# A change to a kernel

A Trainium2 kernel in Tile. Each change is traced through the code before it is run; then its result is given, and at the end why.

## The inputs

From the reference program:

~~~python
D_MODEL = 1024
BATCH = 1
SEQ = 512
DEPTH = 2
DEC_BATCH = 8
DEC_SEQ = 4
PAST_LEN = 4096
PAGE_SIZE = 128
N_MIXERS = 2
N_LRU_LAYERS = (DEPTH + 1) // 2
N_SG_LAYERS = DEPTH // 2
D_RNN = 3 * D_MODEL // 2
N_LRU_HEADS = 16
LRU_BLOCK = D_RNN // N_LRU_HEADS
CONV_W = 4
LRU_C = 8.0
CHUNK = 128
D_SG = 3 * D_MODEL // 2
N_SG_GROUPS = 16
SG_GROUP = D_SG // N_SG_GROUPS
D_FF = 4 * D_MODEL
EPS = 1e-6
kernel_name = "hawk_gmlp_interleaved_decoder_step"
_drawn_inputs = setup_inputs
def setup_inputs(seed: int = 0) -> dict:
    key = jax.random.key(seed)
    ks = iter(jax.random.split(key, 40))
    f32 = jnp.float32
    def nrm(shape, s):
        return jax.random.normal(next(ks), shape, f32) * s
    D = D_MODEL
    NL, NC, H, BS, G = N_LRU_LAYERS, N_SG_LAYERS, N_LRU_HEADS, LRU_BLOCK, N_SG_GROUPS
    a0 = jax.random.uniform(next(ks), (NL, D_RNN), f32, 0.9, 0.999)
    p = a0 ** (1.0 / LRU_C)
    return {
        "x_prompt": nrm((BATCH, SEQ, D), 1.0),
        "x_sample": nrm((DEC_BATCH, DEC_SEQ, D), 1.0),
        "c_prompt": nrm((BATCH, D), 1.0),
        "c_sample": nrm((DEC_BATCH, D), 1.0),
        "state_lru_h": nrm((NL, DEC_BATCH, D_RNN), 0.5),
        "state_lru_conv": nrm((NL, DEC_BATCH, CONV_W - 1, D_RNN), 1.0),
        "ada_w": nrm((DEPTH, D, 6 * D), 0.5 * D ** -0.5),
        "ada_b": nrm((DEPTH, 6 * D), 0.02),
        "norm_g": 1.0 + nrm((DEPTH, 4, D), 0.05),
        "lru_w_in": nrm((NL, D, 2 * D_RNN), D ** -0.5),
        "lru_conv_w": nrm((NL, CONV_W, D_RNN), CONV_W ** -0.5),
        "lru_conv_b": nrm((NL, D_RNN), 0.02),
        "lru_wa": nrm((NL, H, BS, BS), BS ** -0.5),
        "lru_ba": nrm((NL, H, BS), 0.02),
        "lru_wx": nrm((NL, H, BS, BS), BS ** -0.5),
        "lru_bx": nrm((NL, H, BS), 0.02),
        "lru_lambda": jnp.log(p) - jnp.log1p(-p),
        "lru_w_out": nrm((NL, D_RNN, D), D_RNN ** -0.5),
        "sg_w_in": nrm((NC, D, 2 * D_SG), D ** -0.5),
        "sg_b_in": nrm((NC, 2 * D_SG), 0.02),
        "sg_ln_g": 1.0 + nrm((NC, D_SG), 0.05),
        "sg_ln_b": nrm((NC, D_SG), 0.02),
        "sg_ws": nrm((NC, G, CHUNK, CHUNK), CHUNK ** -0.5),
        "sg_bs": 1.0 + nrm((NC, G, CHUNK), 0.1),
        "sg_w_out": nrm((NC, D_SG, D), D_SG ** -0.5),
        "mlp_w_up": nrm((DEPTH, D, D_FF), D ** -0.5),
        "mlp_w_down": nrm((DEPTH, D_FF, D), D_FF ** -0.5),
    }
def setup_inputs(seed=0):
    import zlib
    import numpy as np
    out = dict(_drawn_inputs(seed))
    spreads = {}
    factors = {'lru_ba': 8.0, 'lru_bx': 7.392, 'sg_b_in': 2.737, 'sg_ln_b': 2.839}
    for name, (base, spread) in spreads.items():
        noise = np.random.default_rng([zlib.crc32(name.encode()), seed]).standard_normal(out[name].shape)
        drawn = base * np.exp(spread * noise) if base else spread * noise
        out[name] = __import__('jax').numpy.asarray(drawn.astype(out[name].dtype))
    for name, factor in factors.items():
        out[name] = (out[name] * factor).astype(out[name].dtype)
    return out
~~~

## The kernel

This version passes the check below. Parts that the changes do not touch are left out, as marked.

~~~python
from contextlib import ExitStack
import concourse.bass as bass
import concourse.tile as tile
from concourse import mybir
from concourse.masks import make_identity
from concourse._compat import with_exitstack
F32 = mybir.dt.float32
F32R = mybir.dt.float32r
I32 = mybir.dt.int32
AF = mybir.ActivationFunctionType
ALU = mybir.AluOpType
PSUM = bass.MemoryType.PSUM
P = 128
D = 1024
KD = D // P
SEQ = 512
# ... lines 17 to 19 left out
T = SEQ + NSMP
HW = T // 2
HS = (slice(0, HW), slice(HW, T))
# ... lines 23 to 28 left out
XBW = 3 + SEQ + NS * 7
# ... lines 30 to 34 left out
PAIRS = ((0, 0), (0, 1), (1, 0), (1, 1), (1, 2), (2, 1), (2, 2))
def f32(ap):
    return ap.bitcast(F32)
class Clock:
    def __init__(self):
        self.now, self.tasks, self.forced = 0.0, [], 0
    def add(self, gen, delay=0):
        t = [self.now + delay, gen]
        self.tasks.append(t)
        return t
    def step(self, t):
        d = next(t[1], None)
        if d is None:
            t[1] = None
            self.tasks.remove(t)
        else:
            t[0] = self.now + d
    def tick(self, n=1):
        self.now += n
        for t in list(self.tasks):
            while t[1] is not None and t[0] <= self.now:
                self.step(t)
    def drain(self, *ts):
        self.forced += 1
        for t in ts:
            while t[1] is not None:
                self.step(t)
        self.forced -= 1
@with_exitstack
def trunk_kernel(
# ... lines 65 to 67 left out
    sg_w_in, sg_b_in, sg_ln_g, sg_ln_b, sg_ws, sg_bs, sg_w_out, mlp_w_up, mlp_w_down,
    y_prompt, y_sample, h_prompt, conv_prompt, h_sample, conv_sample, v_sample,
):
    nc = tc.nc
    V = nc.vector
    A = nc.scalar
    uid = [0]
    def nm(s):
        uid[0] += 1
        return f"{s}_{uid[0]}"
    const = ctx.enter_context(tc.tile_pool(name="const", bufs=1))
    wpool = ctx.enter_context(tc.tile_pool(name="wpool", bufs=16))
    accp = ctx.enter_context(tc.tile_pool(name="accp", bufs=3, space=PSUM))
    auxp = ctx.enter_context(tc.tile_pool(name="auxp", bufs=2, space=PSUM))
    gpool = ctx.enter_context(tc.tile_pool(name="gpool", bufs=26))
    bpool = ctx.enter_context(tc.tile_pool(name="bpool", bufs=2))
    def slot(name, dt=F32):
        return gpool.tile([P, SLOT], dt, tag="s", name=nm(name))
    def acc():
        return accp.tile([P, 2, 512], F32, tag="acc", name=nm("acc"))
    def aux():
        return auxp.tile([P, 512], F32, tag="aux", name=nm("aux"))
# ... lines 90 to 97 stand in the diff
    ones = const.tile([P, 32], F32, name="ones")
    V.memset(ones, 1.0 / 32)
    dmean = const.tile([P, P], F32, name="dmean")
    V.memset(dmean, 1.0 / D)
    sel4 = const.tile([P, 32], F32, name="sel4")
    V.tensor_tensor(sel4, ident[:, 0:32], ident[:, 32:64], op=ALU.add)
    V.tensor_tensor(sel4, sel4, ident[:, 64:96], op=ALU.add)
    V.tensor_tensor(sel4, sel4, ident[:, 96:128], op=ALU.add)
    epsc = const.tile([P, 1], F32, name="epsc")
    V.memset(epsc, EPS)
    warm = const.tile([P, 1], F32, name="warm")
    X = const.tile([P, KD, T], F32, name="X")
    HH = const.tile([P, KD, T], F32R, name="HH")
    HL = const.tile([P, KD, T], F32R, name="HL")
    HSM = const.tile([P, KD, NSMP], F32, name="HSM")
    MIX = const.tile([P, KD, T], F32, name="MIX")
    R = const.tile([P, T], F32, name="R")
    MOD = [const.tile([P, NMOD, KD, 9], F32, name=f"MOD{l}") for l in range(2)]
    AM = [[MOD[l][:, i] for i in (1, 2, 4, 5)] for l in range(2)]
    VEC = const.tile([P, KR, V_N], F32, name="VEC")
    wv_in, wv_out = lru_w_in[0], lru_w_out[0]
    class Unit:
        spare = False
        def __init__(self, pos, src, kn, cols):
            self.pos, self.src, self.kn, self.cols = pos, src, kn, cols
            kb = min(kn, 1024 // cols)
            while kn % kb:
                kb -= 1
            self.kb, self.n = kb, kb * cols
            self.npc = (kn // kb) * -(-self.n // 512)
            self.done, self.views, self.gen, self.raws = 0, [], None, []
        def dma(self, upto=None):
            for k0 in range(len(self.raws) * self.kb, self.kn if upto is None else upto, self.kb):
                raw = wtile("raw")
                nc.sync.dma_start(raw[:, 0:self.n].rearrange("p (k n) -> p k n", k=self.kb),
                                  self.src[k0 * P:(k0 + self.kb) * P, :].rearrange("(k p) n -> p k n", p=P))
                self.raws.append(raw)
        def pieces(self):
            for raw in self.raws:
                if not self.spare:
                    hi, lo = wtile("hi", F32R), wtile("lo", F32R)
                for c in range(0, self.n, 512):
# ... lines 140 to 144 left out
                    for k in range(0, st, self.cols):
                        self.views.append((h_[:, k:k + self.cols], l_[:, k:k + self.cols]))
                    A.copy(h_, raw[:, c:c + st])
                    V.tensor_tensor(l_, raw[:, c:c + st], f32(h_), op=ALU.subtract)
                    yield
        def piece(self):
            if self.gen is None:
                self.gen = self.pieces()
            next(self.gen)
            self.done += 1
            return self.done == self.npc
        def lhs(self, j):
            return [(hi[:, j * P:(j + 1) * P], lo[:, j * P:(j + 1) * P]) for hi, lo in self.views]
# ... lines 158 to 160 left out
    class Gates(Unit):
        def __init__(self, pos, w, s):
            self.pos, self.w, self.s = pos, w, s
            self.kb, self.cols, self.n, self.npc = 7, P, 7 * P, 2
            self.done, self.views, self.gen = 0, [], None
        def dma(self):
            raw = wtile("graw")
            nc.gpsimd.memset(raw[:, 0:7 * P], 0.0)
            for j in range(4):
                for kt in range(3):
                    r0, r1_ = max(96 * j, 128 * kt), min(96 * j + 96, 128 * kt + 128)
                    if r0 >= r1_:
                        continue
                    c = KT_PB[kt] * P + 96 * j - KT_M0[kt] * P
                    nc.sync.dma_start(raw[r0 - 128 * kt:r1_ - 128 * kt, c:c + 96],
                                      self.w[0, 4 * self.s + j, r0 - 96 * j:r1_ - 96 * j, :])
            self.raws = [raw]
    class Stream:
        LD, LS = 180, 80
        def __init__(self):
            self.us, self.ix, self.nd, self.ns = [], {}, 0, 0
        def put(self, key, u):
            self.ix[key] = len(self.us)
            self.us.append(u)
        def dma_to(self, i):
            while self.nd <= i:
                self.us[self.nd].dma()
                self.nd += 1
        def split_to(self, i):
            while self.ns <= i:
# ... lines 191 to 201 left out
        def dma_task(self):
            while self.nd < len(self.us):
                w = self.us[self.nd].pos - self.LD - clk.now
# ... lines 205 to 208 left out
        def split_task(self):
            while self.ns < len(self.us):
                u = self.us[self.ns]
                w = u.pos - self.LS + u.done * (self.LS - 12) / u.npc - clk.now
# ... lines 213 to 219 left out
    pos = [0]
    def plan():
        def block(name, w, k0, kn, c0, cols, at, ticks):
            st.put(name, Unit(at, w[k0 * P:(k0 + kn) * P, c0:c0 + cols], kn, cols))
# ... lines 224 to 228 left out
        def gates(s, at):
            for i, w in enumerate((lru_wa, lru_wx)):
# ... lines 231 to 259 left out
        p = mlp_plan(0, p + 288)
        wi, wo = sg_w_in[0], sg_w_out[0]
        for c in range(3):
            block(("su", c), wi, 0, KD, c * 256, 256, p + 48 * c, 0)
        p += 288
        for c in range(6):
            p = block(("sv", c), wi, 0, KD, DR + c * 256, 256, p, 96)
        for c in range(3, 6):
            p = block(("su", c), wi, 0, KD, c * 256, 256, p, 96)
        for c in range(2):
            p = block(("so", c), wo, 0, 6, c * 512, 512, p, 144)
        for c in range(2):
            block(("f", 1, c), wo, 6, 6, c * 512, 512, p + 72 * c, 0)
        mlp_plan(1, p + 288)
    plan()
    def mm3(ps, lhs, rhs, halves, ks=None, col=None):
        n = len(lhs)
        ks = range(n) if ks is None else ks
        for i in ks:
            for a, b in ((0, 0), (0, 1), (1, 0)):
                for h in halves:
# ... lines 281 to 316 stand in the diff
                nc.tensor.matmul(self.ps[:, 0:HW], dmean, p[:, 0:HW], start=True, stop=True)
                return
            n = SEQ - HW
            for j, c0, c1 in ((0, 0, P), (1, 0, P), (1, P, n)):
                nc.tensor.matmul(self.ps[0:c1 - c0, j:j + 1], p[:, c0:c1], dmean[:, 0:1], start=True, stop=True)
            for g in range(4):
                nc.tensor.matmul(self.ps[32 * g:32 * g + 32, 2:3], p[:, n:HW], dmean[:, 0:1], start=True, stop=True,
                                 tile_position=(0, 32 * g))
        def wait(self):
            while self.task[1] is not None:
                if clk.forced:
                    clk.drain(self.task)
                else:
                    yield 2
        def rstd(self, out):
            rstd(out, self.ps[:, 0:HW])
    def rstd(out, ms):
        t_ = slot("rs")[:, 0:HW]
        A.activation(out, ms, AF.Abs_reciprocal_sqrt, bias=epsc)
        A.activation(t_, out, AF.Square)
        V.scalar_tensor_tensor(t_, ms, EPS, t_, op0=ALU.add, op1=ALU.mult)
# ... lines 338 to 340 left out
        V.tensor_tensor(tmp, out, out, op=ALU.mult)
        V.scalar_tensor_tensor(tmp, tmp, -0.5, v, op0=ALU.mult, op1=ALU.mult)
        V.scalar_tensor_tensor(out, tmp, 1.5, out, op0=ALU.add, op1=ALU.mult)
    def smp(ap):
        return ap.rearrange("p k (s t) -> p k s t", t=TS)
    def smp_mod(m):
        n = m.shape[1]
        return m[:, :, 1:9].rearrange("p k (s o) -> p k s o", o=1).to_broadcast([P, n, NS, TS])
    def half_cols(h):
        return (0, HW) if h == 0 else (HW, SEQ)
    def smp_split(k0, k1):
        A.copy(HH[:, k0:k1, SEQ:T], HSM[:, k0:k1])
        V.tensor_tensor(HL[:, k0:k1, SEQ:T], HSM[:, k0:k1], f32(HH[:, k0:k1, SEQ:T]), op=ALU.subtract)
    def smp_scale(Am, k0, k1):
        n = k1 - k0
        w3 = HSM[:, k0:k1]
        V.tensor_tensor(smp(w3), smp(X[:, k0:k1, SEQ:T]), smp_mod(Am[:, k0:k1]), op=ALU.mult)
        V.tensor_tensor(w3, w3, R[:, None, SEQ:T].to_broadcast([P, n, NSMP]), op=ALU.mult)
    def smp_shift(sh, k0, k1):
        V.tensor_tensor(smp(HSM[:, k0:k1]), smp(HSM[:, k0:k1]), smp_mod(sh[:, k0:k1]), op=ALU.add)
    def scale(Am, k, c0, c1):
        wv = MIX[:, k, c0:c1]
        V.scalar_tensor_tensor(wv, X[:, k, c0:c1], Am[:, k, 0:1], R[:, c0:c1], op0=ALU.mult, op1=ALU.mult)
    def shift_split(sh, k, c0, c1):
        wv = MIX[:, k, c0:c1]
        A.activation(HH[:, k, c0:c1], wv, AF.Identity, bias=sh[:, k, 0:1])
        V.scalar_tensor_tensor(HL[:, k, c0:c1], wv, sh[:, k, 0:1], f32(HH[:, k, c0:c1]),
                               op0=ALU.add, op1=ALU.subtract)
    def ada_half_dma(sec, half, ts=None, n=4):
        ts = [] if ts is None else ts
        for k in range(2 * len(ts), 2 * (len(ts) + n), 2):
            t_ = wtile("ada")
            nc.sync.dma_start(t_.rearrange("p (a n) -> p a n", a=2),
                              ada_w[0, k * P:(k + 2) * P, sec * D + half * 512:sec * D + half * 512 + 512]
                              .rearrange("(a p) n -> p a n", p=P))
            ts.append(t_)
        return ts
    crow = wtile("crow")
# ... lines 379 to 381 left out
    r1 = wtile("r1")[0:20, :]
    nc.sync.dma_start(r1[0:8, :], norm_g.rearrange("l j d -> (l j) d"))
    nc.sync.dma_start(r1[8:20, :], ada_b.rearrange("l (j d) -> (l j) d", d=D))
    xsr = wtile("xsr")[0:NSMP, :]
# ... lines 386 to 388 left out
    def x_dma(i):
        xrow.append(wtile("xrow").rearrange("p (i n) -> p i n", i=4))
# ... lines 391 to 402 left out
    def load_vec():
        r2t.extend(wtile("r2") for _ in range(2))
        for i in range(2):
            r2, c0, c1 = r2t[i], i * 768, (i + 1) * 768
            for r, n, src in ((V_ST, 24, state_lru_conv[0].rearrange("s j d -> (s j) d")),
# ... lines 408 to 411 left out
                nc.gpsimd.dma_start(r2[r:r + n, 0:768], src[:, c0:c1])
    def vec_layout():
        for i in range(2):
            px = aux()
            for k in range(6):
                nc.tensor.transpose(px[:, k * V_N:(k + 1) * V_N], r2t[i][0:V_N, k * P:(k + 1) * P],
                                    ident[0:V_N, 0:V_N])
            V.tensor_copy(VEC[:, 6 * i:6 * i + 6, :], px[:, 0:6 * V_N].rearrange("p (k s) -> p k s", s=V_N))
    xfill = slot("fill")[:, 0:512]
    V.memset(xfill, 0.0)
    def fill(n):
        if n:
            psf = aux()
            for _ in range(n):
# ... lines 426 to 428 left out
    def x_layout(k):
        for j in range(2):
            px = aux()
            for i in range(4):
                nc.tensor.transpose(px[:, i * P:(i + 1) * P], xrow[k // 2][:, i, j * P:(j + 1) * P], ident)
            (V.tensor_copy if j else A.copy)(X[:, k + j, 0:SEQ], px)
    def x_sq(k):
        A.activation(MIX[:, k, 0:SEQ], X[:, k, 0:SEQ], AF.Square)
# ... lines 437 to 439 left out
    for i in range(2):
        cth, ci = slot("cth")[0:9, 0:512], cr[:, i * 512:(i + 1) * 512]
        A.activation(cth, ci, AF.Tanh, scale=0.5)
        V.tensor_scalar(cth, cth, 0.5, 0.5, op0=ALU.mult, op1=ALU.add)
        V.tensor_tensor(ci, ci, cth, op=ALU.mult)
    A.activation(warm[0:9], cth[:, 0:1], AF.Abs_reciprocal_sqrt)
    psc = aux()
    for k in range(KD):
        nc.tensor.transpose(psc[:, k * 16:k * 16 + 9], cr[:, k * P:(k + 1) * P], ident[0:9, 0:9])
    V.tensor_copy(scT[:, :, 0:9], psc[:, 0:P].rearrange("p (k s) -> p k s", s=16)[:, :, 0:9])
    def xs_layout():
        px = aux()
        for k in range(KD):
            nc.tensor.transpose(px[:, k * NSMP:(k + 1) * NSMP], xsr[:, k * P:(k + 1) * P], ident[0:NSMP, 0:NSMP])
        V.tensor_copy(X[:, :, SEQ:T], px[:, 0:KD * NSMP].rearrange("p (k s) -> p k s", s=NSMP))
    G1 = const.tile([P, KD, 20], F32, name="G1")
    def g1_layout():
        px = aux()
        for k in range(KD):
            nc.tensor.transpose(px[:, k * 20:(k + 1) * 20], r1[:, k * P:(k + 1) * P], ident[0:20, 0:20])
        V.tensor_copy(G1, px[:, 0:KD * 20].rearrange("p (k s) -> p k s", s=20))
    def ada_add(l, sec, kk, nq, src):
        b = G1[:, kk:kk + nq, 8 + 6 * l + sec:9 + 6 * l + sec]
        V.tensor_tensor(MOD[l][:, sec, kk:kk + nq, :], src, b.to_broadcast([P, nq, 9]), op=ALU.add)
    def ada_derive(l, idx, k0=0, k1=KD):
        g = G1[:, k0:k1, 4 * l + idx:4 * l + idx + 1].to_broadcast([P, k1 - k0, 9])
        am = AM[l][idx][:, k0:k1]
        V.scalar_tensor_tensor(am, am, 1.0 if idx % 2 == 0 else 0.0, g, op0=ALU.add, op1=ALU.mult)
        V.tensor_scalar(am, am, -0.5, None, op0=ALU.mult)
    def ada_mm(ps, ts, ks):
        for k in ks:
            for g in range(4):
                c = (k % 2) * 512 + g * P
                nc.tensor.matmul(ps[32 * g:32 * g + 32, 0:P], scT[:, k, :], ts[k // 2][:, c:c + P],
                                 start=(k == 0), stop=(k == KD - 1), tile_position=(0, 32 * g))
    def ada_half(sec, half, ts, ps=None):
        if ps is None:
# ... lines 477 to 479 left out
        A.copy(raw[:, 0:P], ps[:, 0:P])
        pt = aux()
        nc.tensor.transpose(pt[:, 0:P], raw[:, 0:P], ident)
        ada_add(0, sec, 4 * half, 4, pt[:, 0:P].rearrange("p (g s) -> p g s", g=4)[:, :, 0:9])
    def ada_gen(jobs, every):
        def load(l, blk, k):
            ts_ = [wtile("ada") for _ in range(2)]
# ... lines 487 to 491 left out
        nxt = load(*steps[0])
        yield every
        for i, (l, blk, k) in enumerate(steps):
            ts_, nxt = nxt, load(*steps[i + 1]) if i + 1 < len(steps) else None
            if k == 0:
                ps = aux()
            for g in range(4):
                nc.tensor.matmul(
                    ps[32 * g:32 * g + 32, :], scT[:, k, :], ts_[g // 2][:, (g % 2) * 512:(g % 2) * 512 + 512],
                    start=(k == 0), stop=(k == KD - 1), tile_position=(0, 32 * g))
# ... lines 502 to 505 left out
            A.copy(raw[:, 0:512], ps)
            yield 12
            pt = aux()
            for q in range(4):
                nc.tensor.transpose(pt[:, q * P:(q + 1) * P], raw[:, q * P:(q + 1) * P], ident)
            ptv = pt.rearrange("p (q g s) -> p q g s", q=4, g=4)
            for g in range(4):
                c = blk * 2048 + g * 512
                ada_add(l, c // D, (c % D) // P, 4, ptv[:, :, g, 0:9])
            for idx in ((0,), (1,), (2, 3))[blk]:
                ada_derive(l, idx)
            yield every - 12
    class Chain:
        def __init__(self, l, idx, S, h, nxt):
            self.l, self.idx, self.S, self.h, self.nxt = l, idx, S, h, nxt
            self.k = 0
            self.task = clk.add(self.run())
        def need(self, k):
            clk.forced += 1
            while self.k <= k and self.task[1] is not None:
                clk.step(self.task)
            clk.forced -= 1
        def run(self):
            h, Gm, nxt = self.h, AM[self.l][self.idx], self.nxt
            Rh = R[:, HS[h]]
            c0, c1 = half_cols(h)
            yield from self.S.wait()
            self.S.rstd(Rh)
            yield 14
            if h == 1:
                w = slot("us")
                w3 = w[:, 0:KD * NSMP].rearrange("p (k s) -> p k s", k=KD)
                V.tensor_tensor(w3, MIX[:, :, SEQ:T], R[:, None, SEQ:T].to_broadcast([P, KD, NSMP]), op=ALU.mult)
                V.tensor_tensor(smp(w3), smp(w3), smp_mod(Gm), op=ALU.mult)
                V.tensor_tensor(X[:, :, SEQ:T], X[:, :, SEQ:T], w3, op=ALU.add)
                yield 8
            S2 = None if nxt is None else Stat()
            for k in range(0, KD, 2):
                wv = MIX[:, k:k + 2, c0:c1]
                V.tensor_tensor(wv, wv, R[:, None, c0:c1].to_broadcast([P, 2, c1 - c0]), op=ALU.mult)
                for j in range(k, k + 2):
                    V.scalar_tensor_tensor(X[:, j, c0:c1], MIX[:, j, c0:c1], Gm[:, j, 0:1], X[:, j, c0:c1],
                                           op0=ALU.mult, op1=ALU.add)
                if S2 is not None:
                    S2.add2(X[:, k:k + 2, HS[h]], MIX[:, k:k + 2, HS[h]])
                yield 4
            if nxt is None:
# ... lines 553 to 557 left out
            Am, sh = AM[nxt[0]][nxt[1]], MOD[nxt[0]][:, 3 * (nxt[1] // 2)]
# ... lines 559 to 563 left out
            for k in range(0, KD, 2):
                wv = MIX[:, k:k + 2, c0:c1]
                for j in range(k, k + 2):
                    scale(Am, j, c0, c1)
                    shift_split(sh, j, c0, c1)
                self.k += 2
                yield 40
    def first_sweeps(key, chains, evac):
        for h in range(2):
            for grp in ((0, 1, 2, 3), (4, 5)):
                lhs = [st.get(key(m // 2)).lhs(m % 2) for m in grp]
                ps = [acc() for _ in range(len(grp) // 2)]
                for k in range(KD):
                    chains[h].need(k)
                    for i in range(len(grp)):
                        for a in (0, 1):
                            mm(ps[i // 2][:, i % 2, 0:HW], lhs[i][k][a], HH[:, k, HS[h]], k + a == 0, False)
                for i, m in enumerate(grp):
                    for k in range(KD):
                        mm(ps[i // 2][:, i % 2, 0:HW], lhs[i][k][0], HL[:, k, HS[h]], False, k == KD - 1)
                    if i % 2:
                        for j in range(2):
                            evac(m - 1 + j, ps[i // 2][:, j, 0:HW], h)
    def mix_add(m, ps, first):
        mv = MIX[:, m].rearrange("p (h n) -> p h n", h=2)
        if first:
            A.copy(mv, ps[:, :, 0:HW])
        else:
# ... lines 592 to 598 stand in the diff
            mm3(ps, lhs(m), rhs, (0, 1))
            mix_add(m, ps, False)
            for h in range(2):
                S[h].add(MIX[:, m, HS[h]])
        if rows:
            rows.add(both)
# ... lines 605 to 610 stand in the diff
                        mm3(ps[i // 2], lhs(m), rhs, (h,), ks=ks, col=i % 2)
                        if i % 2 and ks is parts[-1]:
                            mv = MIX[:, m - 1:m + 1, HS[h]]
                            V.tensor_tensor(mv, mv, ps[i // 2][:, :, 0:HW], op=ALU.add)
                            S[h].add2(mv, slot("sq")[:, 0:T].rearrange("p (j n) -> p j n", j=2))
                            if rows and h == 1:
                                rows.add((m - 1, m))
            if rows and h == 1:
                rows.finish(S[1])
            else:
                chains.append(Chain(l, idx, S[h], h, nxt))
        return chains
    class LastRows:
        TT = ((HW, HW + P), (HW + P, SEQ))
        def __init__(self, Gm):
            self.Gm = Gm
            self.rows = [wtile("fr") for _ in self.TT] + [slot("fs")]
        def add(self, ms):
            m = ms[0]
            for j in ms:
# ... lines 631 to 686 stand in the diff
                g = k % 4
                nc.tensor.matmul(pst[32 * g:32 * g + 32, h, 0:HW], ones, MIX[:, k, HS[h]],
                                 start=(k < 4), stop=(k >= 4), tile_position=(0, 32 * g))
    sh0, A0 = MOD[0][:, 0], AM[0][0]
    def hin_scaled(k0, k1):
        ada_derive(0, 0, k0, k1)
        V.tensor_tensor(smp(HSM[:, k0:k1]), smp(X[:, k0:k1, SEQ:T]), smp_mod(A0[:, k0:k1]), op=ALU.mult)
        smp_split(k0, k1)
        for k in range(k0, k1):
            A.activation(HH[:, k, 0:SEQ], X[:, k, 0:SEQ], AF.Identity, scale=A0[:, k, 0:1])
            V.scalar_tensor_tensor(HL[:, k, 0:SEQ], X[:, k, 0:SEQ], A0[:, k, 0:1], f32(HH[:, k, 0:SEQ]),
                                   op0=ALU.mult, op1=ALU.subtract)
    def hin_full(k0, k1):
        w3 = HSM[:, k0:k1]
        V.tensor_tensor(w3, w3, R[:, None, SEQ:T].to_broadcast([P, k1 - k0, NSMP]), op=ALU.mult)
        smp_shift(sh0, k0, k1)
        smp_split(k0, k1)
        for k in range(k0, k1):
            scale(A0, k, 0, SEQ)
            shift_split(sh0, k, 0, SEQ)
    K0, K1 = range(4), range(4, KD)
# ... lines 708 to 723 left out
    V.tensor_tensor(MIX[:, :, SEQ:T], X[:, :, SEQ:T], X[:, :, SEQ:T], op=ALU.mult)
    accs = [acc() for _ in range(3)]
    def g0_mm(m, k):
        hi, lo = (u0, u0, u1)[m].views[k]
        s = slice(P * (m % 2), P * (m % 2) + P)
        for i, (w, r) in enumerate(((hi, HH), (hi, HL), (lo, HH))):
            for h in (0, 1):
                mm(accs[m][:, h, 0:HW], w[:, s], r[:, k, HS[h]], k == 0 and i == 0, k == KD - 1 and i == 2)
# ... lines 732 to 750 left out
    sq = slot("p0")[:, 0:T].rearrange("p (h n) -> p h n", h=2)
    def sums(h):
        pst = aux()
        for k in range(KD):
            g = k % 4
            nc.tensor.matmul(pst[32 * g:32 * g + 32, 0:HW], ones, MIX[:, k, HS[h]],
                             start=(k < 4), stop=(k >= 4), tile_position=(0, 32 * g))
        A.copy(sq[:, h], pst[:, 0:HW])
    def mean_rstd(h):
        pst = aux()
        nc.tensor.matmul(pst[:, 0:HW], dmean, sq[:, h], start=True, stop=True)
        rstd(R[:, HS[h]], pst[:, 0:HW])
    gts, xbs, xcs, xhs, xls, yhs, yls = {}, {}, {}, {}, {}, {}, {}
    ux0 = st.us[st.ix["x", 0, 0]:][:2]
    ux0[0].spare = True
    for m in range(3):
# ... lines 767 to 773 left out
        V.tensor_tensor(gts[m][:, 0:T].rearrange("p (h n) -> p h n", h=2), accs[m][:, :, 0:HW],
                        R.rearrange("p (h n) -> p h n", h=2), op=ALU.mult)
        if m == 0:
            for _ in range(4):
# ... lines 778 to 785 left out
    x0 = [ux0[0].lhs(0), ux0[0].lhs(1), ux0[1].lhs(0)]
    LC = const.tile([P, KR, 4], F32, name="LC")
    def lru_consts():
        lw = slot("lw")
        def lc(i):
            return lw[:, i * KR:(i + 1) * KR]
# ... lines 792 to 797 left out
        V.tensor_tensor(z, z, lam, op=ALU.min)
        yield 1
        V.tensor_scalar(z, z, -87.0, None, op0=ALU.max)
        V.tensor_scalar(kf, z, 1.4426950408889634, 12582912.0, op0=ALU.mult, op1=ALU.add)
# ... lines 802 to 811 left out
        V.tensor_scalar(kf, kf, 127.0, 8388608.0, op0=ALU.add, op1=ALU.mult)
# ... lines 813 to 815 left out
        V.tensor_tensor(w_, pp, f32(lwi), op=ALU.mult)
        yield 2
        V.tensor_scalar(q_, w_, 2.0, None, op0=ALU.add)
        V.reciprocal(q_, q_)
        yield 2
        V.tensor_tensor(q_, q_, w_, op=ALU.mult)
        V.tensor_tensor(q2, q_, q_, op=ALU.mult)
# ... lines 823 to 829 left out
        V.scalar_tensor_tensor(pp, pp, 2.0, q_, op0=ALU.mult, op1=ALU.mult)
        V.tensor_scalar(z, lam, -1.0, 0.0, op0=ALU.mult, op1=ALU.max)
        yield 2
        V.tensor_tensor(pp, pp, z, op=ALU.add)
# ... lines 834 to 838 left out
    def xb_evac(m, ps):
        xb = xbs[m] = slot("xb")
        xs = xb[:, XS0:XBW].rearrange("p (s c) -> p s c", c=7)
        V.memset(xb[:, 0:3], 0.0)
        V.tensor_copy(xs[:, :, 0:3], VEC[:, m, V_ST:V_ST + 24].rearrange("p (s c) -> p s c", c=3))
        n = SEQ - HW
        A.copy(xb[:, 3:3 + HW], ps[:, 0, 0:HW])
        A.copy(xb[:, 3 + HW:XS0], ps[:, 1, 0:n])
        A.copy(xs[:, :, 3:7], ps[:, 1, n:HW].rearrange("p (s c) -> p s c", c=4))
        convs.append(clk.add(conv(m), 4))
    def conv(m):
# ... lines 850 to 861 left out
        xs = xb[:, XS0:XBW].rearrange("p (s c) -> p s c", c=7)
        V.scalar_tensor_tensor(xc[:, SEQ:T].rearrange("p (s c) -> p s c", c=4), xs[:, :, 3:7], w3,
# ... lines 864 to 866 left out
        xhs[m], xls[m] = slot("xh", F32R), slot("xl", F32R)
        A.copy(xhs[m][:, 0:T], xc[:, 0:T])
        yield 6
        V.tensor_tensor(xls[m][:, 0:T], xc[:, 0:T], f32(xhs[m][:, 0:T]), op=ALU.subtract)
        V.tensor_copy(CST[:, m, 0:3], xb[:, SEQ:SEQ + 3])
        V.tensor_copy(CST[:, m, 3:27].rearrange("p (s c) -> p s c", c=3), xs[:, :, 4:7])
    def g_evac(m, ps):
        gts[m] = slot("gt")
        A.activation(gts[m][:, 0:T].rearrange("p (h n) -> p h n", h=2), ps[:, :, 0:HW], AF.Gelu_apprx_tanh)
    def g_copy(m, ps):
        gts[m] = slot("gt")
        A.copy(gts[m][:, 0:T].rearrange("p (h n) -> p h n", h=2), ps[:, :, 0:HW])
    def branch(name, s, evac):
        for i, ms in ((0, (0, 1)), (1, (2,))):
            u = st.get((name, s, i))
            for j, mt in enumerate(ms):
                ps = acc()
                mm3(ps, u.lhs(j), hin_rhs, (0, 1))
                evac(3 * s + mt, ps)
    ths = {}
    def gates(s):
        clk.drain(*convs)
# ... lines 889 to 902 stand in the diff
    def chain(s, with_y=True):
        ms = range(3 * s, 3 * s + 3)
        av, tv = {}, {}
        for m in ms:
            av[m], tv[m] = (MIX[:, m], MIX[:, 3 + m]) if s == 0 else (slot("a"), slot("a2"))
            thr, thi, c2 = ths[0, m], ths[1, m], LC[:, m, 2:3]
            A.activation(av[m][:, 0:T], thr[:, 0:T], AF.Exp, scale=c2, bias=c2)
            A.activation(tv[m][:, 0:T], thr[:, 0:T], AF.Tanh, scale=c2, bias=c2)
            V.scalar_tensor_tensor(thi[:, 0:T], thi[:, 0:T], 1.0, xcs.pop(m)[:, 0:T], op0=ALU.add, op1=ALU.mult)
            yield 10
        for m in ms:
            thr = ths[0, m]
            A.activation(thr[:, 0:T], av[m][:, 0:T], AF.Square)
            V.scalar_tensor_tensor(thr[:, 0:T], thr[:, 0:T], 1.0, tv.pop(m)[:, 0:T], op0=ALU.add, op1=ALU.mult)
            yield 4
        for m in ms:
            thr = ths[0, m]
            A.activation(thr[:, 0:T], thr[:, 0:T], AF.Sqrt, scale=-1.0)
            yield 4
        for m in ms:
            mu, b, a = ths.pop((0, m)), ths.pop((1, m)), av[m]
# ... lines 924 to 940 left out
    def y_split(m, yh, yl):
        g = gts.pop(m)
        yhs[m], yls[m] = yh, yl
        A.copy(yh[:, 0:T], g[:, 0:T])
# ... lines 945 to 950 left out
    def wout(s, cs):
        rhs = [(yhs[m], yls[m]) for m in range(3 * s, 3 * s + 3)]
        for c in cs:
            u = st.get(("w", s, c))
            for j in range(2):
                ps = acc()
                mm3(ps, u.lhs(j), rhs, (0, 1))
                mix_add(2 * c + j, ps, s == 0)
    accs = [acc() for _ in range(3)]
    for m in range(3):
        mm3(accs[m], x0[m], hin_rhs, (0, 1), ks=K0)
# ... lines 962 to 971 left out
    for m in range(3):
        mm3(accs[m], x0[m], hin_rhs, (0, 1), ks=K1)
        xb_evac(m, accs[m])
    t_ada = clk.add(ada_gen([(0, 1), (0, 2)], 85))
    def g0_shift():
        pa = aux()
        for u, c0 in zip(ug0, (0, 256)):
            for k in range(KD):
                g = k % 4
                nc.tensor.matmul(pa[32 * g:32 * g + 32, c0:c0 + u.cols], scP[:, k, :], u.raw_of(k),
                                 start=(k < 4), stop=(k >= 4), tile_position=(0, 32 * g))
        w = slot("gsh")
        A.copy(w[:, 0:384], pa[:, 0:384])
# ... lines 985 to 1000 left out
    clk.drain(t_lc, t_g0)
# ... lines 1002 to 1005 left out
    clk.drain(t_c0)
# ... lines 1007 to 1009 left out
    clk.drain(t_y)
    wout(0, range(4))
    branch("x", 2, xb_evac)
    clk.drain(t_c1, clk.add(y_task(1)))
# ... lines 1014 to 1018 left out
    clk.drain(t_c2)
# ... lines 1020 to 1023 left out
    clk.drain(t_c3, t_ada, t_y)
# ... lines 1025 to 1029 left out
    def singles(ms, n):
        return [((a, b), (range(n),)) for a, b in zip(ms[::2], ms[1::2])]
    def state_out():
        for (src, n, outs) in ((HST, 9, ((0, 1, h_prompt.rearrange("l s d -> (l s) d")),
# ... lines 1034 to 1036 left out
            for b in range(3):
                pt = aux()
                for q in range(4):
                    nc.tensor.transpose(pt[0:n, q * P:(q + 1) * P], src[:, 4 * b + q, :], ident)
                o = slot("st")
                V.tensor_copy(o[0:n, 0:512], pt[0:n, :])
                for lo_, hi_, dst in outs:
                    nc.gpsimd.dma_start(dst[:, b * 512:(b + 1) * 512], o[lo_:hi_, 0:512])
                yield 30
    def final6(i, rhs, groups_a, l, idx, nxt):
        return final_proj(lambda m: st.get(("f", i, m // 4)).lhs(m % 4), rhs, (),
                          (groups_a, singles(range(8), 6)), l, idx, nxt)
    chains = final6(0, rhs, [(range(6), (range(3), range(3, 6))), ((6, 7), (range(6),))], 0, 1, (0, 2))
    def mlp(l, nxt, chains, tasks):
        for q in range(4):
            hh, hl = [None] * 8, [None] * 8
            def evac(m, ps, h=None):
                if hh[m] is None:
                    hl[m] = slot("hl", F32R)
                    hh[m] = slot("hh", F32R)
                w = slot("hf")
                if h is None:
                    dl, dh, dw = [t_[:, 0:T].rearrange("p (h n) -> p h n", h=2) for t_ in (hl[m], hh[m], w)]
                else:
                    dl, dh, dw = hl[m][:, HS[h]], hh[m][:, HS[h]], w[:, HS[h]]
                A.activation(dw, ps, AF.Relu)
                A.activation(dw, dw, AF.Square)
                A.copy(dh, dw)
                V.tensor_tensor(dl, dw, f32(dh), op=ALU.subtract)
            if q == 0:
                first_sweeps(lambda c: ("u", l, 0, c), chains, evac)
                for t in tasks:
                    clk.add(t)
            for c in range(3 if q == 0 else 0, 4):
                u = st.get(("u", l, q, c))
                for j in range(2):
                    ps = acc()
                    mm3(ps, u.lhs(j), hin_rhs, (0, 1))
                    evac(2 * c + j, ps[:, :, 0:HW])
            rhs = list(zip(hh, hl))
            if q == 3:
                return final_proj(lambda m: st.get(("d", l, 3, m // 2)).lhs(m % 2), rhs, (0, 1),
                                  (singles(range(2, 8), 8),) * 2, l, 3, nxt)
            for c in range(4):
                u = st.get(("d", l, q, c))
                for j in range(2):
                    ps = acc()
                    mm3(ps, u.lhs(j), rhs, (0, 1))
                    mix_add(2 * c + j, ps, q == 0)
    sg = {}
    def sg_prepare():
# ... lines 1088 to 1097 left out
        for b in range(2):
            wr = wtile("ws").rearrange("p (g s) -> p g s", g=8)
            nc.sync.dma_start(wr, sg_ws[0, 8 * b:8 * b + 8].rearrange("g t s -> t g s"))
            nc.gpsimd.affine_select(wr, wr, [[0, 8], [-1, P]], ALU.is_ge, 0.0, base=0, channel_multiplier=1)
            wrs.append(wr)
# ... lines 1103 to 1106 left out
        for b in range(2):
            L = wtile("lnl")[0:32, 0:768]
# ... lines 1109 to 1115 left out
            Ls.append(L)
# ... lines 1117 to 1122 left out
        for b in range(4):
            wr = wrs[b // 2]
            if b % 2 == 0:
                V.tensor_reduce(W1[:, 4 * b:4 * b + 8, 0], wr, axis=mybir.AxisListType.X, op=ALU.add)
                wt = wtile("wT")
            pt = aux()
            for q in range(4):
                nc.tensor.transpose(pt[:, q * P:(q + 1) * P], wr[:, 4 * (b % 2) + q, :], ident)
# ... lines 1131 to 1160 left out
    def spatial_gate(chains):
        vp, us = {}, {}
        vs = []
# ... lines 1164 to 1166 left out
        def u_evac(m, ps, h=None):
# ... lines 1168 to 1183 left out
        def vsmp(c, u, bt):
            pa = aux()
# ... lines 1186 to 1219 left out
        clk.drain(*vts, t_prep)
# ... lines 1221 to 1301 left out
        clk.drain(t_mix)
# ... lines 1303 to 1311 left out
        for c in range(2):
            u = st.get(("so", c))
            for j in range(4):
# ... lines 1315 to 1317 left out
                if m == 6:
                    clk.drain(t_back)
                mix_add(m, ps, True)
        clk.drain(t_back)
# ... lines 1322 to 1325 left out
        for c0, c1 in ((0, P), (P, 2 * P), (2 * P, HW)):
# ... lines 1327 to 1338 left out
    clk.drain(*[t for t in clk.tasks])
# ... lines 1340 to 1345 left out
def kernel(**inputs):
# ... lines 1347 to 1353 left out
    for name in _INS:
        a = _np.ascontiguousarray(inputs[name])
        arrays[f"in_{name}_dram"] = a
        args.append(nc.dram_tensor(f"in_{name}_dram", a.shape, _mybir.dt.from_np(a.dtype), kind="ExternalInput").ap())
    for i, (shape, dtype) in enumerate(_OUTS):
        dt = _mybir.dt.from_np(_np.dtype(dtype))
        args.append(nc.dram_tensor(f"out_{i}_dram", shape, dt, kind="ExternalOutput").ap())
# ... lines 1361 to 1364 left out
~~~

## The check

Each version is built for the chip and then run in the instruction-level simulator with its race detector on. The run must end, and the outputs must be finite and agree with the reference within bounds. A version can fail by a data race, a semaphore race, a deadlock, NaN or inf, wrong values, a read of memory that it has not written, or a refusal by the build. The simulator fills memory that was never written with NaN and refuses most reads of bytes that still belong to an earlier tile. Tile gives a tile its slot at its first write; tiles of one tag take their slots in the order in which the code first writes them, while other ready work may be reordered; a deadlock over slots is found when the kernel is built. The race detector takes semaphore waits and drains, with what follows from them, as order. Queue order serves between TensorE's matmuls and transposes, except in the row-tile case below; on another engine it does not order a compute instruction's write after an earlier compute instruction's read, whatever the distance. It also counts as data races, when nothing orders them, two engines on one PSUM bank and 32-partition quadrant, reads included; two matmuls from different row tiles of one tiling mode into one bank and quadrant; and two Pool instructions in which different Q7 cores both read or both write the same 16 partitions, the cores being counted from each operand's start partition. A wait on an engine's compute instruction covers its earlier compute instructions. Most reads of SBUF or PSUM bytes last written under another tensor's name are refused, padding included.

## Change 1, to the kernel above

~~~diff
--- before.py
+++ after.py
@@ -90,8 +90,8 @@
     def wtile(name, dt=F32):
         return wpool.tile([P, 1024], dt, tag="w", name=nm(name))
     clk = Clock()
-    def mm(out, lhsT, rhs, start, stop):
-        nc.tensor.matmul(out, lhsT, rhs, start=start, stop=stop)
+    def mm(out, lhsT, rhs, start, stop, pos=None):
+        nc.tensor.matmul(out, lhsT, rhs, start=start, stop=stop, tile_position=pos)
         clk.tick()
     ident = const.tile([P, P], F32, name="ident")
     make_identity(nc, ident)
@@ -281,36 +281,42 @@
                     mm(ps[:, h if col is None else col, 0:HW], lhs[i][a], rhs[i][b][:, HS[h]],
                        i == 0 and a + b == 0, i == n - 1 and a == 1)
     hin_rhs = [(HH[:, k], HL[:, k]) for k in range(KD)]
+    SN, RX = 2, 7
     class Stat:
-        def __init__(self, rows=False):
-            self.q, self.ps, self.n, self.rows = [], None, 0, rows
+        def __init__(self, rows=False, n=4):
+            self.q, self.ps, self.n, self.rows, self.np = [], None, 0, rows, n
             self.task = clk.add(self.pump())
-        def sq(self):
-            if self.n % 2 == 0:
-                self.cur = slot("sq")
-            return self.cur[:, (self.n % 2) * HW:(self.n % 2 + 1) * HW]
         def add(self, src, delay=6):
-            q = self.sq()
-            A.activation(q, src, AF.Square)
-            self.push(q, delay)
+            i = self.n % 2
+            if i == 0:
+                self.cur = slot("sq")[:, 0:T].rearrange("p (j n) -> p j n", j=2)
+            A.activation(self.cur[:, i], src, AF.Square)
+            self.n += 1
+            if i:
+                self.push(self.cur, delay)
         def add2(self, src, q, delay=6):
             A.activation(q, src, AF.Square)
-            self.push(q[:, 0], delay)
-            self.push(q[:, 1], delay)
+            self.n += 2
+            self.push(q, delay)
         def push(self, q, delay):
-            self.q.append((clk.now + delay, q))
-            self.n += 1
+            if self.np < 4 and 2 < self.n <= 2 * (5 - self.np):
+                V.tensor_tensor(self.q[0][1], self.q[0][1], q, op=ALU.add)
+            else:
+                self.q.append((clk.now + delay, q))
         def pump(self):
-            for i in range(2):
-                while not clk.forced and (len(self.q) < 4 * i + 4 or self.q[4 * i + 3][0] > clk.now):
+            for i in range(0, self.np, 2):
+                j = min(i + 1, self.np - 1)
+                while not clk.forced and (len(self.q) <= j or self.q[j][0] > clk.now):
                     yield 2
                 if i == 0:
                     pa = aux()
-                for g in range(4):
-                    nc.tensor.matmul(pa[32 * g:32 * g + 32, 0:HW], ones, self.q[4 * i + g][1],
-                                     start=(i == 0), stop=(i == 1), tile_position=(0, 32 * g))
+                for g in range(2 * (j - i + 1)):
+                    nc.tensor.matmul(pa[32 * g:32 * g + 32, 0:HW], ones, self.q[i + g // 2][1][:, g % 2],
+                                     start=(i == 0), stop=(i + 2 + g // 2 >= self.np), tile_position=(0, 32 * g))
             p = slot("pt")
             A.copy(p[:, 0:HW], pa[:, 0:HW])
+            if self.rows:
+                self.hook()
             yield 10
             self.ps = aux()
             if not self.rows:
@@ -592,7 +598,7 @@
             V.tensor_tensor(mv, mv, ps[:, :, 0:HW], op=ALU.add)
     def final_proj(lhs, rhs, both, groups, l, idx, nxt):
         A.activation(warm, epsc, AF.Abs_reciprocal_sqrt)
-        S = [Stat(), Stat(nxt is None)]
+        S = [Stat(n=SN), Stat(nxt is None, SN)]
         rows = LastRows(AM[l][idx]) if nxt is None else None
         for m in both:
             ps = acc()
@@ -605,6 +611,16 @@
         chains = []
         for h in range(2):
             for grp, parts in groups[h]:
+                if rows and h == 1 and grp[-1] == RX:
+                    rows.residual()
+                if rows and h == 1 and grp[-1] == KD - 1:
+                    for j, m in enumerate(grp):
+                        ps = acc()
+                        mm3(ps, lhs(m), rhs, (1,), col=0)
+                        V.tensor_tensor(MIX[:, m, HS[1]], MIX[:, m, HS[1]], ps[:, 0, 0:HW], op=ALU.add)
+                        S[1].add(MIX[:, m, HS[1]])
+                        rows.finish_tile(j)
+                    break
                 ps = [acc() for _ in range(len(grp) // 2)]
                 for ks in parts:
                     for i, m in enumerate(grp):
@@ -631,56 +647,69 @@
                 A.activation(MIX[:, j, HW:SEQ], MIX[:, j, HW:SEQ], AF.Identity, scale=self.Gm[:, j, 0:1])
             v = smp(MIX[:, m:m + 2, SEQ:T])
             V.tensor_tensor(v, v, smp_mod(self.Gm[:, m:m + 2]), op=ALU.mult)
-            if m < KD - 2:
-                clk.add(self.turn(m), 14)
-        def transposes(self, out, src, ms, c0, c1):
-            for i, m in enumerate(ms):
-                nc.tensor.transpose(out[0:c1 - c0, i * P:(i + 1) * P], src[:, m, c0:c1], ident)
-        def samples(self, out, src, m):
+            clk.add(self.turn(m, [MIX[:, j, HW:T] for j in ms]), 14)
+        def transposes(self, out, srcs, c0, c1):
+            for i, v in enumerate(srcs):
+                nc.tensor.transpose(out[0:c1 - c0, i * P:(i + 1) * P], v[:, c0 - HW:c1 - HW], ident)
+        def samples(self, out, v, m):
             g = 32 * (m % 4)
-            nc.tensor.matmul(out[g:g + 32, 0:P], src[:, m, SEQ:T], ident, start=True, stop=True, tile_position=(0, g))
-        def turn(self, m):
+            nc.tensor.matmul(out[g:g + 32, 0:P], v[:, SEQ - HW:HW], ident, start=True, stop=True, tile_position=(0, g))
+        def turn(self, m, vs, eng=A):
             pl = acc()
             for i, (c0, c1) in enumerate(self.TT):
-                self.transposes(pl[:, 0, 256 * i:256 * i + 256], MIX, (m, m + 1), c0, c1)
-            for j in (m, m + 1):
-                self.samples(pl[:, 1], MIX, j)
+                self.transposes(pl[:, 0, 256 * i:256 * i + 256], vs, c0, c1)
+            for j in range(2):
+                self.samples(pl[:, 1], vs[j], m + j)
             yield 4
+            copy = eng.copy if eng is A else eng.tensor_copy
             for i, (c0, c1) in enumerate(self.TT):
-                A.copy(self.rows[i][0:c1 - c0, m * P:(m + 2) * P], pl[0:c1 - c0, 0, 256 * i:256 * i + 256])
+                copy(self.rows[i][0:c1 - c0, m * P:(m + 2) * P], pl[0:c1 - c0, 0, 256 * i:256 * i + 256])
             g, b = 32 * (m % 4), m // 4
-            A.copy(self.rows[2][g:g + 64, b * P:(b + 1) * P], pl[g:g + 64, 1, 0:P])
-        def finish(self, S):
-            t6 = self.turn(KD - 2)
-            next(t6)
-            xr = [wtile("xr") for _ in self.TT] + [slot("xs")]
-            for i, (c0, c1) in enumerate(self.TT):
-                px = acc()
-                for b in range(2):
-                    self.transposes(px[:, b], X, range(4 * b, 4 * b + 4), c0, c1)
-                V.tensor_copy(xr[i][0:c1 - c0].rearrange("p (b n) -> p b n", b=2), px[0:c1 - c0])
-            clk.drain(S.task)
+            copy(self.rows[2][g:g + 64, b * P:(b + 1) * P], pl[g:g + 64, 1, 0:P])
+        def residual(self):
             px = aux()
             for k in range(KD):
-                self.samples(px[:, (k // 4) * P:(k // 4 + 1) * P], X, k)
-            V.tensor_copy(xr[2][:, 0:256], px[:, 0:256])
-            for _ in t6:
-                pass
+                self.samples(px[:, (k // 4) * P:(k // 4 + 1) * P], X[:, k, HW:T], k)
+            self.xs = slot("xs")
+            A.copy(self.xs[:, 0:256], px[:, 0:256])
+        def finish_tile(self, j):
+            n = SEQ - HW
+            if j == 0:
+                self.w = slot("lw")[:, 0:T].rearrange("p (j n) -> p j n", j=2)
+            m, w = KD - 2 + j, self.w[:, j]
+            V.tensor_scalar(w[:, 0:n], MIX[:, m, HW:SEQ], self.Gm[:, m, 0:1], None, op0=ALU.mult)
+            V.tensor_tensor(smp(self.w[:, j:j + 1, n:HW]), smp(MIX[:, m:m + 1, SEQ:T]), smp_mod(self.Gm[:, m:m + 1]),
+                            op=ALU.mult)
+        def finish(self, S):
+            pxs = [acc() for _ in self.TT]
+            def xt(i):
+                c0, c1 = self.TT[i]
+                for b in range(2):
+                    self.transposes(pxs[i][:, b], [X[:, j, HW:T] for j in range(4 * b, 4 * b + 4)], c0, c1)
+            xt(0)
+            t6 = self.turn(KD - 2, [self.w[:, 0], self.w[:, 1]])
+            S.hook = lambda: next(t6)
+            clk.drain(S.task)
             rt = slot("rt")
             r, t_, ms = rt[:, 0:3], rt[:, 4:7], S.ps[:, 0:3]
             A.activation(r, ms, AF.Abs_reciprocal_sqrt, bias=epsc)
             A.activation(t_, r, AF.Square)
             V.scalar_tensor_tensor(t_, ms, EPS, t_, op0=ALU.add, op1=ALU.mult)
             V.scalar_tensor_tensor(r, t_, -3.0, r, op0=ALU.add, op1=ALU.mult)
-            for i, (n, w) in enumerate(((P, D), (SEQ - HW - P, D), (P, 256))):
-                x = xr[i][0:n, 0:w]
-                V.scalar_tensor_tensor(x, self.rows[i][0:n, 0:w], r[0:n, i:i + 1], x, op0=ALU.mult, op1=ALU.add)
-                if i < 2:
-                    nc.sync.dma_start(y_prompt[0, self.TT[i][0]:self.TT[i][1], :], x)
-                else:
-                    for b in range(2):
-                        nc.sync.dma_start(y_sample.rearrange("s t (b g c) -> b g (s t) c", b=2, g=4)[b],
-                                          x[:, b * P:(b + 1) * P])
+            xt(1)
+            for _ in t6:
+                pass
+            for i, nr, cs in ((0, P, (0, 512, D)), (2, P, (0, 256)), (1, SEQ - HW - P, (0, 512, D))):
+                for b, (c, c_) in enumerate(zip(cs, cs[1:])):
+                    o = self.rows[i][0:nr, c:c_]
+                    V.scalar_tensor_tensor(o, o, r[0:nr, i:i + 1], pxs[i][0:nr, b] if i < 2 else self.xs[:, 0:256],
+                                           op0=ALU.mult, op1=ALU.add)
+                    if i < 2:
+                        nc.sync.dma_start(y_prompt[0, self.TT[i][0]:self.TT[i][1], c:c_], o)
+                    else:
+                        for b in range(2):
+                            nc.gpsimd.dma_start(y_sample.rearrange("s t (b g c) -> b g (s t) c", b=2, g=4)[b],
+                                                o[:, b * P:(b + 1) * P])
     def sum_mm(ks):
         for h in range(2):
             for k in ks:
@@ -889,14 +918,39 @@
         convs.clear()
         for wi in range(2):
             u = st.get(("c", s, wi))
-            for mt in range(3):
+            rhs = [(xhs[3 * s + kt], xls[3 * s + kt]) for kt in range(3)]
+            lhs = {p: u.views[i] for i, p in enumerate(PAIRS)}
+            ps = [None] * 3
+            lo_, hi_ = slice(0, 64), slice(64, P)
+            def diag(kt, prods):
+                for a, b in prods:
+                    for h in range(2):
+                        mm(ps[kt][:, h, 0:HW], lhs[kt, kt][a], rhs[kt][b][:, HS[h]], a + b == 0, a == 1)
+            def corners(kt):
+                for a, b in ((0, 0), (0, 1), (1, 0)):
+                    for h in range(2):
+                        nc.tensor.matmul(ps[kt + 1][:, h, 0:HW], lhs[kt, kt + 1][a][hi_], rhs[kt][b][hi_, HS[h]],
+                                         start=False, stop=False, tile_position=(64, 0))
+                        clk.tick(0.4)
+                        mm(ps[kt][:, h, 0:HW], lhs[kt + 1, kt][a][lo_], rhs[kt + 1][b][lo_, HS[h]],
+                           False, False, (0, 0))
+            def evac(mt):
                 m = 3 * s + mt
-                ps = acc()
-                idx = [(i, kt) for i, (kt, mm_) in enumerate(PAIRS) if mm_ == mt]
-                mm3(ps, [u.views[i] for i, _ in idx], [(xhs[3 * s + kt], xls[3 * s + kt]) for _, kt in idx], (0, 1))
                 th = ths[wi, m] = slot("th")
-                A.activation(th[:, 0:T].rearrange("p (h n) -> p h n", h=2), ps[:, :, 0:HW], AF.Tanh,
+                A.activation(th[:, 0:T].rearrange("p (h n) -> p h n", h=2), ps[mt][:, :, 0:HW], AF.Tanh,
                              scale=0.5, bias=LC[:, m, wi:wi + 1])
+            for kt in range(3):
+                ps[kt] = acc()
+                diag(kt, ((0, 0), (0, 1)))
+                if kt == 2:
+                    v = ths[wi, 3 * s][:, 0:1]
+                    nc.tensor.matmul(ps[1][0:1, 0, HW:HW + 1], v, v, start=False, stop=False)
+                if kt:
+                    corners(kt - 1)
+                    diag(kt - 1, ((1, 0),))
+                    evac(kt - 1)
+            diag(2, ((1, 0),))
+            evac(2)
     def y_prod(m, mu):
         V.tensor_tensor(gts[m][:, 0:T], mu[:, 0:T], gts[m][:, 0:T], op=ALU.mult)
     mus = {}
~~~

### Trace

1. The hunks, in the diff's order.
- `mm`: gains a `pos` argument, passed on as `tile_position`.
- `Stat`: queues pairs `[P, 2, HW]`. With `n=SN=2` it pre-adds pairs on VectorE. `pump` writes `aux` quadrants. A `hook` is added.
- `final_proj`: uses `Stat(n=SN)`. It calls `rows.residual()` and handles tiles 6 and 7 of half 1 separately, one `acc()` each.
- `LastRows`: `turn` takes views. `residual` and `finish_tile` are new. `finish` keeps two `acc` tiles `pxs` live and reads PSUM directly. Stores are split by column, and the sample stores move to GpSimd.
- `gates`: three live `acc` tiles. `diag` uses full-K matmuls. `corners` uses K=64 matmuls at row tiles 64 and 0. A 1x1 matmul goes into `ps[1][0:1, 0, HW:HW + 1]`.

2. Sizes. `NSMP` is 8·4 = 32, taken from the reference shapes because its line is left out. So T = 544, HW = 272, `SEQ - HW` = 240, and `TT` = ((272, 400), (400, 512)). An `acc` tile has two banks, one per `h`, and the pool holds three slots.

3. `Stat.push` with `np` = 2. The add condition is `2 < n <= 6`.
- n = 2 appends `q[0]`.
- n = 4 and n = 6 add into `q[0]`.
- n = 8 appends `q[1]`.

All eight tiles are counted. `pump` makes one trip, i = 0 and j = 1, and waits for `len(self.q) > 1`. It then issues four matmuls, g = 0..3, on `q[g // 2][:, g % 2]`. Each has `start=True`, and `stop` is `2 + g // 2 >= 2`, which is true. All four quadrants are written, so the `dmean` sum is unchanged. With the default `np` = 4, trips i = 0 and 2 consume four pairs, with `stop` set on i = 2 only.

In `Chain`, `add2` queues views of MIX, but that Stat has `np` = 4 and performs no in-place add. In the `both` loop each `add` alternates i = 0, 1 within its own Stat, so both halves of `cur` are written before `push`.

4. `final_proj` for the last layer, h = 1. The groups are (2,3), (4,5), (6,7). `grp[-1] == RX` holds on (6,7), so `residual()` runs and writes `self.xs[:, 0:256]`. It takes this from eight `samples` matmuls that cover columns 0:128 (k = 0..3) and 128:256 (k = 4..7) on four quadrants.

Tiles 6 and 7 then raise n to 7 and 8, and `finish_tile` fills `w[:, j, 0:240]` and `w[:, j, 240:272]`. MIX is squared unscaled, as required.

Can `pump` reach `self.hook()` before `S.hook` is set? `q[1]` is appended at n = 8 with delay 6. No `mm` follows, since `transposes` does not tick. `finish` sets `S.hook` before `clk.drain(S.task)`, so the hook exists when it is called.

5. `acc` slots in `finish`. First writes come in the order `pxs[0]` (`xt(0)`), `pl` (hook), `pxs[1]` (`xt(1)`), which makes three tiles for three slots. The earlier holders are the `ps` tiles of m = 6 and 7, released by their VectorE adds. Also among them is the `pl` of `turn(4)`, added with delay 14 and finished 18 ticks later, inside the 24 `mm` ticks of m = 6. No holder waits on later work. `pl` is read by ScalarE only and `pxs` by VectorE only. `aux` holds `px`, `pa` and `S.ps` in turn, each released by a copy traced earlier.

6. Coverage of the corners. Heads span 96 rows of a 384-row group.
- Head 1 is 96:192. Pair (0,1) needs input rows 96:128, inside `hi_` = 64:128. Pair (1,0) needs rows 128:192, local 0:64, equal to `lo_`.
- Head 2 is 192:288. Pair (1,2) needs local 64:128, equal to `hi_`. Pair (2,1) needs local 0:32, inside `lo_`.

The dropped rows are zeros from the `memset` in `Gates.dma`. `lhsT` and `rhs` both start at the partition named by `tile_position`, so the operands are legal and the values are preserved.

7. Flags. `diag(kt, ((0,0),(0,1)))` starts each bank once, on `a + b == 0`. `corners` adds with `start=False`, and `diag(kt - 1, ((1,0),))` stops. `ps[kt + 1]` is started before `corners(kt)`, because the call is `corners(kt - 1)` after `diag(kt, ...)`. No second start clears an open group.

8. Row tiles within one `corners` call. The row-64 matmul writes `ps[kt + 1]` and the row-0 matmul writes `ps[kt]`. These are two live tiles, so they occupy different banks and do not conflict.

9. Row tiles across the calls. `corners(0)` writes `ps[1][:, h]` from row tile 64. `corners(1)` writes `ps[1][:, h]` from row tile 0, also with K = 64, into the same banks and all four quadrants. The Trainium skill, "PSUM — Partial Sum Buffer", says different row tiles must not use one bank at once and software must order them. The check says queue order does not serve across row tiles. Is there a semaphore chain from the last row-64 write to the first row-0 write?

The TensorE stream runs `corners(0)`, `diag(0, (1,0))`, `ps[2] = acc()` with `diag(2, ...)`, the 1x1 matmul, then `corners(1)`. `evac(0)` on ScalarE reads `ps[0]` and waits on `diag(0, (1,0))`. That instruction is later on the queue than all of `corners(0)`, and a wait covers the engine's earlier instructions.

The 1x1 matmul reads `v = ths[wi, 3 * s][:, 0:1]`, which `evac(0)` writes, so TensorE waits on ScalarE there. `corners(1)` is written after that matmul and writes the same tile `ps[1]`. For h = 0 it shares the bank, so it follows the waiting matmul. For h = 1 the row-0 matmul is written after the h = 0 pair and sits behind it on the queue, provided that trace order is kept. The chain therefore exists for h = 0, and for h = 1 provided that trace order is kept.

10. The 1x1 matmul itself. Its output is column 272 of bank 0, one fp32 element at byte 1088, which is 4-byte aligned. It has `start=False`, so it clears no bits. The start of `diag(1, ...)` cleared the whole bank's bits, so this element is overwritten rather than added onto unwritten memory. `evac(1)` reads `0:HW` only, so column 272 is never read. `v` is an F32 tanh output on 128 partitions with K = 128, a different tiling mode from the corners. It is finite.

Its `stop=False` is followed on that bank by `diag(1, ((1,0),))` with stop set. Whether groups are checked per element is not printed.

11. Reuse between `wi` trips. With three slots, the next `ps[0]` takes the slot freed by `evac(0)`, which saw row tile 0 and will see row tile 0 again. The slot of `ps[2]` alternates in the same way. Any reuse waits on a ScalarE release, which itself waited on a stop matmul later than the corners. The slot held three at a time is released in trace order, so no cycle forms.

12. Stores. `o` is updated in place by one VectorE instruction with one PSUM input, `pxs[i][0:nr, b]`. `rows[i]` columns 768:1024 are copied in the `for _ in t6` loop, which precedes the update. The inner `for b in range(2)` shadows `b` only on i = 2, which has a single outer trip. The DRAM column ranges are disjoint. `rows[2]` and `xs` cover 128 partitions by 256 columns, all written.

13. Weighing. No step found a fault that is certain. The riskiest new access is the pair of K=64 row tiles writing `ps[1]` from `corners(0)` and `corners(1)`. It is closed by `nc.tensor.matmul(ps[1][0:1, 0, HW:HW + 1], v, v, ...)`, whose read of `ths[wi, 3 * s]` orders TensorE behind `evac(0)`. The residual risk is a reordering of the h = 1 corner ahead of that matmul, then slot pressure on tag "s", whose total cannot be formed from the printed lines. The forecast is a pass.

Verdict before the run: it passes the check (chance of passing: 70 in 100).

### Result

The version passed the check.

## Why change 1 passed

A near version failed with a data race:

~~~text
PsumBankConflict: PSUM bank conflict (core 0): PE WRITE(acc_148_1271) and the earlier PE WRITE(acc_148_1271) both use PSUM bank 4, partitions 0-31, and nothing orders them: the earlier instruction is PE instruction #694 and engine PE is only synchronized with PE instructions through #677. PSUM collision: two Tensor Engine matmuls from different row tiles (stationary operands at SBUF partitions 64 and 0, tiling mode 64x128) write the same PSUM bank quadrant (partitions 0-127 and 0-127) without ordering. The PE array runs different row tiles of one tiling mode concurrently; on trn2 this is NRT error 1004 (PSUM_COLLISION) at 4 or more fp32 columns per matmul and silently wrong sums at 1-2 colum [cut]
~~~

From that version to this one:

~~~diff
--- before.py
+++ after.py
@@ -943,4 +943,7 @@
                 ps[kt] = acc()
                 diag(kt, ((0, 0), (0, 1)))
+                if kt == 2:
+                    v = ths[wi, 3 * s][:, 0:1]
+                    nc.tensor.matmul(ps[1][0:1, 0, HW:HW + 1], v, v, start=False, stop=False)
                 if kt:
                     corners(kt - 1)
~~~

The weakest place is `ps[1]` in `gates`. `corners(0)` writes `ps[1][:, h, 0:HW]` with `tile_position=(64, 0)`, and `corners(1)` writes the same two banks with `(0, 0)`; both contract 64 partitions. The deciding rule is in the message and in the Trainium skill, "PSUM — Partial Sum Buffer": different row tiles of one tiling mode must not write one bank quadrant unordered, and queue order does not serve.

The line that keeps it right is `nc.tensor.matmul(ps[1][0:1, 0, HW:HW + 1], v, v, start=False, stop=False)`. Its operand `v = ths[wi, 3 * s][:, 0:1]` is written by the activation in `evac(0)`, which waited for `diag(0, ((1, 0),))`, issued after all of `corners(0)`. TensorE so waits on a semaphore chain that covers the row-64 writes before it issues `corners(1)`. With `start=False` no written-bits are cleared, and column 272 lies outside the `0:HW` that `evac` reads.

The near version lacks that matmul. Its message names two writes to `acc_148_1271`, bank 4, from stationary operands at partitions 64 and 0, with PE synchronized only through #677 while the earlier write is #694. The tile is `ps[1]`, the only one of the three that both row tiles write. The earlier kernel used `mm3` with no row tiles here. A chip run: not run.

The trace in hindsight. Step 9 decided it: it found both row tiles on `ps[1]` and traced the chain through `evac(0)` and the 1x1 matmul.

Step 11 is false at "The slot of `ps[2]` alternates in the same way": `ps[2]` is written from row tile 64 alone among the corners, and no printed line shows which slot a new tile takes. Its closing reason, the release by `evac`, is what orders reuse.

Step 2 took `NSMP` from the reference shapes, and step 5 relied on left-out lines. Step 5 is also false at "each released by a copy traced earlier": `S.ps` is read by the `Abs_reciprocal_sqrt` activation and a `scalar_tensor_tensor` in `finish`, not by a copy. The pass settles the h = 1 order, the tag "s" slots and the group check.

To carry over. When a change splits matmuls into K=64 row tiles, list for each PSUM tile every `tile_position` row that writes it, across calls as well as within one. Where two rows of one tiling mode meet in one bank and quadrant, find a semaphore chain or an explicit drain between the last write of the first row and the first write of the second.
